# A change to a kernel

A Trainium2 kernel in raw Bass. Each change is traced through the code before it is run; then its result is given, and at the end why.

## The inputs

From the reference program:

~~~python
D_MODEL = 1024
BATCH = 1
SEQ = 256
DEPTH = 2
N_BRANCH = 4
MIX_W = D_MODEL // N_BRANCH
HEAD_DIM = 64
CONV_A_K = 31
NA_HEADS = MIX_W // HEAD_DIM
NA_ROWS = 8
NA_COLS = 16
GRID_W = 64
DIL_HEADS = MIX_W // HEAD_DIM
DIL_PAIRS = ((128, 1), (512, 4), (2048, 16))
SWA_Q_HEADS = MIX_W // HEAD_DIM
SWA_KV_HEADS = SWA_Q_HEADS // 2
SWA_WINDOW = 128
Q_BLOCK = 128
ROPE_THETA = 500000.0
ROPE_DIMS = HEAD_DIM // 4
D_FF = 2816
FFN_CONV_K = 3
EPS = 1e-6
NEG_INF = -1e30
IN_SIZES = (
    N_BRANCH * D_MODEL,
    2 * MIX_W,
    3 * NA_HEADS * HEAD_DIM,
    3 * DIL_HEADS * HEAD_DIM,
    SWA_Q_HEADS * HEAD_DIM,
    2 * SWA_KV_HEADS * HEAD_DIM,
)
N_IN = sum(IN_SIZES)
IN_SPLITS = [int(s) for s in np.cumsum(IN_SIZES)[:-1]]
DEPTH_2 = 1
CHUNK = 128
SSD_INNER = D_MODEL
SSD_HEADDIM = 64
SSD_HEADS = SSD_INNER // SSD_HEADDIM
SSD_GROUPS = 2
SSD_STATE = 128
SSD_CONV = 4
SSD_CONV_DIM = SSD_INNER + 2 * SSD_GROUPS * SSD_STATE
LRU_WIDTH = D_MODEL
LRU_BLOCKS = 4
def setup_inputs(seed=0):
    out = dict(first_inputs(seed))
    for name, value in second_inputs(seed + 1).items():
        if name != "x":
            out[name + "_2"] = value
    return out
def setup_inputs(seed=0):
    import zlib
    import numpy as np
    out = dict(_drawn_inputs(seed))
    spreads = {}
    factors = {'g_mix': 3.23,
     'gate_b': 8.0,
     'a_conv_b': 4.246,
     'a_ln_g': 3.628,
     'a_ln_b': 8.0,
     'na_qn': 8.0,
     'na_kn': 8.0,
     'na_rpb': 3.077,
     'dil_qn': 8.0,
     'dil_kn': 8.0,
     'swa_qn': 8.0,
     'swa_kn': 8.0,
     'swa_sink': 8.0,
     'ffn_conv_b': 4.457,
     'norm_mix_2': 3.556,
     'ssd_conv_b_2': 5.661,
     'ssd_norm_2': 29.068,
     'lru_conv_b_2': 8.386,
     'lru_b_a_2': 35.22,
     'lru_b_i_2': 50.322,
     'norm_ffn_2': 14.743,
     'ffn_conv_b_2': 21.062,
     'norm_final_2': 23.243,
     'ssd_d_2': 64.0}
    for name, (base, spread) in spreads.items():
        noise = np.random.default_rng([zlib.crc32(name.encode()), seed]).standard_normal(out[name].shape)
        drawn = base * np.exp(spread * noise) if base else spread * noise
        out[name] = __import__('jax').numpy.asarray(drawn.astype(out[name].dtype))
    for name, factor in factors.items():
        out[name] = (out[name] * factor).astype(out[name].dtype)
    return out
~~~

## The kernel

This version passes the check below. Parts that the changes do not touch are left out, as marked.

~~~python
from contextlib import ExitStack, contextmanager
import numpy as np
import concourse.bass as bass
from concourse import mybir
F32 = mybir.dt.float32
F32R = mybir.dt.float32r
ALU = mybir.AluOpType
ACT = mybir.ActivationFunctionType
AX = mybir.AxisListType.X
P = 128
T = 256
D = 1024
CH = D // P
# ... lines 14 to 56 left out
HEADS, GROUPS = 16, 2
RET_H = 4
FF2 = 3072 // P
GATED_AT = (41, 81, 97)
AHEAD2 = 121
UNITS2 = CH + SSD_T + 1 + 4 + CH + CH + CH + CH + CH + 3 * 2 * CH + CH + 3 * FF2
W15 = T + T // 2
P2, NP2 = columns([("g_mix", CH), ("g_ffn", CH), ("g_out", CH), ("ssd_conv", 5 * SSD_T), ("dt_bias", 1), ("a_log", 1),
# ... lines 65 to 71 stand in the diff
                   ("dil", 2 * T), ("swa", 2 * T)])
STEP = {}
class Desk:
    def __init__(self, eng, name, per_trip, found):
        self.eng, self.name, self.per_trip, self.found = eng, name, per_trip, found
        self.n, self.loops, self.n_loops, self.last = {}, [], 0, None
# ... lines 78 to 84 left out
    def skip(self, sem, k=1, role="wait"):
        self.n[(sem.name, role)] = self.n.get((sem.name, role), 0) + k * STEP.get(sem.name, 1)
    def next(self, sem, k=1, role="wait"):
        self.skip(sem, k, role)
        return self.value(sem, role)
    def inc(self, sem, k=1):
        self.skip(sem, k, "made")
        self.last = sem
        return k * STEP.get(sem.name, 1)
    def made(self, sem, back=0):
        return self.value(sem, "made", back)
# ... lines 96 to 99 left out
        before = dict(self.n)
# ... lines 101 to 108 left out
def program(nc, t, per_trip, found, blocks=3):
    with ExitStack() as ctx:
        def sb(name, n, dt=F32):
            return ctx.enter_context(nc.sbuf_tensor(name, [P, n], dt))
        def signal(name, step=1):
            sem = ctx.enter_context(nc.semaphore(name))
            STEP[sem.name] = step
            return sem
        raw = [sb(f"raw{s}", D) for s in range(RING)]
        w_hi = [sb(f"w_hi{s}", D, F32R) for s in range(RING)]
        w_lo = [sb(f"w_lo{s}", D, F32R) for s in range(RING)]
        both = sb("both", 2 * CH * T, F32R)
        h_hi, h_lo = (both, 0), (both, 1)
        y_hi, y_lo = sb("y_hi", 2 * CH * T, F32R), sb("y_lo", 2 * CH * T, F32R)
        f_hi, f_lo = sb("f_hi", 2 * T, F32R), sb("f_lo", 2 * T, F32R)
        zero = sb("zero", T, F32R)
        x = sb("x", 2 * D)
        common = sb("common", NK0)
        A1, NA1 = columns([("gates", 4 * CH * T), ("qk", QKT * T), ("v", 2 * VT * P), ("u", 2 * (T + TAPS - 1)),
                           ("conv", 2 * T), ("sg", 2 * T), ("sc", 4 * 2 * T), ("pts", 2 * 2 * T),
                           ("consts", NK1), ("bias", 4 * 2 * T)])
        A2, NA2 = columns([("xb", CH * T), ("r", CH * T), ("i", CH * T), ("qk", CH * T), ("xbc", SSD_T * T),
                           ("xdt", 2 * D), ("cb", GROUPS * W15), ("seg", 3 * W15), ("dt", 2 * T), ("tab", 4 * HEADS),
                           ("merged", CH * T), ("consts", NK2)])
        A2R, _ = columns([("v", 2 * D), ("y", CH * T), ("p", 2 * W15)])
        arena = sb("arena", max(NA1, NA2))
        rows, rstd = sb("rows", T), sb("rstd", T)
        small = sb("small", 64)
        pre = sb("pre", 4 * T)
# ... lines 138 to 142 left out
        def a2(name, lo, n, parts=P, table=A2):
            lo = lo + table[name]
            return arena[0:parts, lo:lo + n] if isinstance(lo, int) else arena[0:parts, bass.ds(lo, n)]
        def ar(name, lo, n, parts=P):
            return a2(name, lo, n, parts, A2R)
        def c2(name, lo, n, parts=P):
            return a2("consts", K2[name] + lo, n, parts)
        def p2(name, lo=0, n=1, parts=P):
# ... lines 151 to 157 stand in the diff
        def gate_home(k, half):
            n, g = MIX_ORDER[k]
            return a1("gates", half * 4 * D + n * D + g * 512, 512)
        def mixed_tokens(half, lo, n):
            return a1("qk", half * D + lo, n)
# ... lines 163 to 177 left out
        def bank(b, lo=0, n=512):
            return psum[:, b * 512 + lo:b * 512 + lo + n]
        def tok(buf, half, lo=0, n=D):
            return buf[:, half * D + lo:half * D + lo + n]
        def slot(s):
            return bank(4 + s, 0, T)
        def turned_chunk(c, lo=0, n=T):
# ... lines 185 to 192 stand in the diff
            return bank(4 + slots[c % 2] if c >= 4 else c % 2, c // 2 % 2 * T + lo, n)
        def merged_tokens(half, lo, n):
            return a2("merged", half * D + lo, n)
# ... lines 196 to 218 left out
        vec, act_own = signal("vec"), signal("act_own")
# ... lines 220 to 237 left out
        consts2_full = signal("consts2_full", 16)
        soft_in, soft_exp, soft_out = signal("soft_in"), signal("soft_exp"), signal("soft_out")
        conv_done, a_ready, at_ready, m2_ready, root_ready, root_out = (
# ... lines 241 to 252 stand in the diff
            signal(n) for n in ("v_ready", "rs_ready", "rp_ready", "ry_ready", "ryf_ready", "rsq_ready"))
        rstat_ready, rsd_ready, rrow_ready, rbc_ready, rn_ready = (
            signal(n) for n in ("rstat_ready", "rsd_ready", "rrow_ready", "rbc_ready", "rn_ready"))
# ... lines 256 to 261 left out
        def _(sp):
            d = Desk(sp, "sp", per_trip, found)
            sp.dma_start(common[:, :], t["common"]).then_inc(loaded, d.inc(loaded))
            for q in range(4):
                sp.dma_start(chunk(pre if q < 2 else arena, 2 * (q % 2), 2).rearrange("p (c t) -> p c t", c=2),
# ... lines 267 to 269 left out
            def load_group(at, u, s):
# ... lines 271 to 274 left out
                lo = part * D // RING
                if n == 2:
                    first, lo = first + part // 2, part % 2 * D // 2
                unit = t["units"][at + first:at + first + step * (n - 1) + 1:step, :, lo:lo + D // n].rearrange("u p c -> p u c")
# ... lines 279 to 299 left out
            for layer in range(DEPTH):
# ... lines 301 to 303 left out
                for u in range(done, mixed):
# ... lines 305 to 307 left out
                    elif u < UNITS_BEFORE:
# ... lines 309 to 355 left out
        def _(pool):
            d = Desk(pool, "pool", per_trip, found)
            def low(s):
                pool.wait_ge(hi_ready, d.next(hi_ready))
                pool.wait_ge(unit_done, d.next(unit_done, 1, "slot"))
                pool.tensor_tensor(w_lo[s][:, 0:D // 2], raw[s][:, 0:D // 2], w_hi[s][:, 0:D // 2].bitcast(F32), ALU.subtract)
                pool.tensor_tensor(w_lo[s][:, D // 2:D], raw[s][:, D // 2:D], w_hi[s][:, D // 2:D].bitcast(F32), ALU.subtract)\
# ... lines 363 to 369 left out
        def _(act):
# ... lines 371 to 376 left out
            def high(n=1):
                for _ in range(n):
# ... lines 379 to 385 left out
                    act.activation(w_hi[s][:, :], raw[s][:, :], ACT.Copy).then_inc(hi_ready, d.inc(hi_ready))
            def root_mean_square(load):
                act.activation(small[:, 57:58], small[:, 60:61], ACT.Sqrt)
                for half in range(2):
# ... lines 390 to 396 left out
                    act.activation(small[:, 6 + half:7 + half], small[:, 9 + 2 * half:10 + 2 * half], ACT.Sqrt, scale=1.0 / D,
# ... lines 398 to 401 left out
                    act.activation(rows[:, half * P:(half + 1) * P], ident, ACT.Copy, scale=small[:, 4 + half:5 + half])\
                        .then_inc(diag_ready, d.inc(diag_ready))
            def norm(load, gain, ahead=0, new_params=False, beside=0):
# ... lines 405 to 408 left out
                for c in range(CH):
# ... lines 410 to 413 left out
                    act.activation(chunk(h_hi, c), turned_chunk(c), ACT.Copy, scale=prm[:, gain + c:gain + c + 1])\
# ... lines 415 to 417 left out
            def copy_low(k):
                src, dst = low_part(k)
                act.activation(dst, src, ACT.Copy).then_inc(low_out, d.inc(low_out))
            def late_norm(gain, spare, first):
# ... lines 422 to 427 left out
                for c in range(CH):
# ... lines 429 to 432 left out
                    act.activation(chunk(h_hi, c), raw_chunk(c, spare), ACT.Copy, scale=prm[:, gain + c:gain + c + 1])\
# ... lines 434 to 442 left out
                act.activation(small[:, 6:7], small[:, 0:1], ACT.Sqrt, scale=1.0 / D, bias=small[:, 60:61])
                act.activation(small[:, 7:8], small[:, 2:3], ACT.Sqrt, scale=1.0 / D, bias=small[:, 3:4])\
# ... lines 445 to 450 left out
                act.activation(rstd[:, :], bank(2, 0, T), ACT.Copy).then_inc(rows_ready, d.inc(rows_ready))
# ... lines 452 to 463 left out
            def turned_scores(h):
                act.wait_ge(pt_ready, d.next(pt_ready))
                act.activation(a1("pts", h * 512, 512), bank(2), ACT.Copy).then_inc(pts_ready, d.inc(pts_ready))
            def y_high(p):
                act.wait_ge(o_ready, d.next(o_ready))
                act.activation(chunk(y_hi, PIECES[p][4]), bank(3, T, T), ACT.Copy).then_inc(yhi_ready, d.inc(yhi_ready))
# ... lines 470 to 472 left out
            for layer in range(DEPTH):
# ... lines 474 to 481 left out
                def save_gate_bias():
                    act.wait_ge(bias_turned, d.next(bias_turned))
                    act.activation(a1("sc", 0, P)[0:4 * CH], bank(0, 0, P)[0:4 * CH], ACT.Copy).then_inc(act_own, d.inc(act_own))
                    act.wait_ge(d.last, d.made(d.last))
                    act.dma_start(gate_rows1[layer].rearrange("(k x) -> k x", x=P), a1("sc", 0, P)[0:4 * CH]).then_inc(bias_saved, d.inc(bias_saved))
                def load_gate_bias(n):
                    if n == 0:
                        act.wait_ge(bias_saved, d.next(bias_saved))
                    rows_of_n = gate_rows1[layer:layer + 1].rearrange("a (c n x) -> a n c x", n=4, x=P)[:, n].broadcast_to([P, CH, P])
                    act.dma_start(a1("gates", n * D, D).rearrange("p (c x) -> p c x", x=P), rows_of_n)\
# ... lines 492 to 499 left out
                def spread_gains():
                    act.wait_ge(gain_out, d.next(gain_out))
                    if layer == 0:
                        act.wait_ge(consts1_full, 16)
                        act.wait_ge(gain_out, d.next(gain_out))
                        act.activation(ck("hstat", 0, 4 * ROPE), bank(2, 6 * HD, 4 * ROPE), ACT.Copy).then_inc(act_own, d.inc(act_own))
                    for k, (first, step, n) in enumerate(((0, 3, 2), (4, 1, 2), (1, 5, 2), (7, 1, 2), (9, 1, 2), (2, 1, 1))):
                        rows_of_two = ck("hsel", 0, QKT * P).rearrange("p (t h d) -> p t h d", h=2, d=HD)[:, first:first + step * (n - 1) + 1:step]
                        row = bank(2, k * HD, HD).unsqueeze(1).unsqueeze(1).broadcast_to([P, n, 2, HD])
                        last = act.activation(rows_of_two, row, ACT.Copy, scale=1.0 if k % 2 else SCALE)
# ... lines 510 to 519 left out
                def queries(g):
                    act.wait_ge(kn_ready, d.next(kn_ready))
                    for half in range(2):
                        lo, n = GROUP_KEYS[g]
                        tiles = slice(0, 4, 3) if lo == 1 else slice(0, 2) if lo else slice(2, 4)
                        last = act.activation(group_tokens(g, half, 0, 512).rearrange("p (t d) -> p t d", d=P)[:, tiles],
                                              group_bank(g, half).rearrange("p (t d) -> p t d", d=P)[:, tiles], ACT.Copy)
                        if GROUP_TILES[g] < 4:
                            last = act.activation(a1("v", (half * VT + VT - 1) * P, P), group_bank(g, half)[:, 3 * P:4 * P], ACT.Copy)
                    last.then_inc(act_free, d.inc(act_free, 2))
                def turned_tiles(b, j, n):
                    act.wait_ge(qt_ready, d.next(qt_ready))
                    act.activation(a1("qk", j * T, n * T), bank(b, 0, n * T), ACT.Copy).then_inc(qk_ready, d.inc(qk_ready))
# ... lines 533 to 549 left out
                for half in range(2):
                    last = act.activation(a1("v", half * VT * P, 4 * P), group_bank(3, half), ACT.Copy)
# ... lines 552 to 563 left out
                for p in range(len(PIECES)):
# ... lines 565 to 570 left out
                    if p == LN_AT + 2:
                        act.wait_ge(var_ready, d.next(var_ready))
                        act.activation(rows[:, :], bank(3, 0, T), ACT.Copy).then_inc(var_out, d.inc(var_out))
# ... lines 574 to 587 left out
                    else:
# ... lines 589 to 593 left out
                        act.activation(chunk(y_hi, 0, 2), a1("sg", 0, 2 * T), ACT.Copy).then_inc(yhi_ready, d.inc(yhi_ready))
# ... lines 595 to 598 left out
                def feed_high(b, *homes):
                    n = T // len(homes)
                    for k, home in enumerate(homes):
                        act.wait_ge(mixf_ready, d.next(mixf_ready))
                        act.activation(f_hi[:, b * T + k * n:b * T + (k + 1) * n], home[:, k * n:(k + 1) * n], ACT.Copy)\
                            .then_inc(fhi_ready, d.inc(fhi_ready))
                def mixed_highs(g, pair):
                    act.wait_ge(mt_ready, d.next(mt_ready))
                    for k in range(4):
                        if k >= 2:
                            act.wait_ge(mlo_ready, d.next(mlo_ready))
                        act.activation(chunk(y_hi, CH + 4 * g + k), mixed_turned(g, pair, k), ACT.Copy, scale=0.5)\
# ... lines 611 to 625 left out
                def middle(j, b, k):
# ... lines 627 to 629 left out
                    act.activation(pre[:, (2 * b + k) * T:(2 * b + k + 1) * T], slot(2 * b + k), ACT.Identity,
                                   scale=at(1), bias=at(3)).then_inc(pre_ready, d.inc(pre_ready))
                def ffn_gate(b):
                    act.wait_ge(cg_ready, d.next(cg_ready))
                    act.activation(pre[:, 2 * b * T:(2 * b + 1) * T], pre[:, 2 * b * T:(2 * b + 1) * T], ACT.Silu)\
# ... lines 635 to 690 left out
                    .then_inc(pre_ready, d.inc(pre_ready))
            def parts_high(buf, c, src, n=1):
                act.activation(chunk(y_hi, buf * CH + c, n), src, ACT.Copy).then_inc(yhi2_ready, d.inc(yhi2_ready))
# ... lines 694 to 700 stand in the diff
                if c and c % 2 == 0:
                    act.wait_ge(conv_done, d.next(conv_done, 2))
                    parts_high(1, c - 2, a2("xb", (c - 2) * T, 2 * T), 2)
            s = take()
            act.activation(a2("dt", 0, T, HEADS), slot(s)[0:HEADS, :], ACT.Identity, bias=p2("dt_bias", 0, 1, HEADS))\
# ... lines 706 to 708 left out
            act.activation(small[0:HEADS, 58:59], p2("a_log", 0, 1, HEADS), ACT.Exp).then_inc(act_own, d.inc(act_own))
            act.wait_ge(d.last, d.made(d.last))
            act.activation(small[0:HEADS, 58:59], small[0:HEADS, 58:59], ACT.Copy, scale=-1.0).then_inc(act_own, d.inc(act_own))
# ... lines 712 to 714 left out
            for c in range(SSD_T):
# ... lines 716 to 723 left out
                    xbc_silu(c - 1)
                if c == 10:
                    act.wait_ge(cum_ready, d.next(cum_ready))
# ... lines 727 to 732 stand in the diff
            xbc_silu(SSD_T - 1)
            def decays(b):
                act.wait_ge(conv_done, d.next(conv_done))
# ... lines 736 to 742 left out
            for b in range(4):
# ... lines 744 to 750 left out
                        .then_inc(act_free, d.inc(act_free))
                    if k % 2:
                        high()
# ... lines 754 to 764 stand in the diff
                    for k in (2 * q, 2 * q + 1):
                        if k >= 2:
                            act.wait_ge(root_out, d.next(root_out))
# ... lines 768 to 770 left out
            def gate_rows(first=False):
# ... lines 772 to 774 left out
                for half in range(2):
                    act.activation(pre[:, half * 512:(half + 1) * 512], bank(4 + next_slot()), ACT.Sigmoid).then_inc(act_out, d.inc(act_out))
            def branch_passes():
                d.skip(unit_done, 4)
                next_slot(), next_slot()
            for c in range(CH + 2):
                if c < CH:
                    act.activation(a2("merged", c * T, T), slot(take()), ACT.Gelu_apprx_tanh).then_inc(act_free, d.inc(act_free))
# ... lines 783 to 791 stand in the diff
                high(4)
                branch_passes()
            for h in range(HEADS):
                act.wait_ge(seg_ready, d.next(seg_ready))
                act.activation(seg(h), seg(h), ACT.Exp).then_inc(dec_ready, d.inc(dec_ready))
                if h % 2 == 0:
# ... lines 798 to 803 stand in the diff
                    act.wait_ge(prod_ready, d.next(prod_ready))
                    act.activation(a2("seg", (c - 1) % 4 * T, T), a2("xbc", (c - 1) * T, T), ACT.Square)\
                        .then_inc(sq_ready, d.inc(sq_ready))
            act.wait_ge(prod_ready, d.next(prod_ready))
            act.activation(a2("seg", (CH - 1) % 4 * T, T), a2("xbc", (CH - 1) * T, T), ACT.Square)\
                .then_inc(sq_ready, d.inc(sq_ready))
            def head_square(h):
                act.wait_ge(ryf_ready, d.next(ryf_ready))
                act.activation(a2("seg", h % 2 * 2 * T, 2 * T), ar("y", 2 * h * T, 2 * T), ACT.Square)\
# ... lines 813 to 815 left out
            for h in range(RET_H):
# ... lines 817 to 824 left out
                if h in (1, 2):
                    for q in (2 * h - 2, 2 * h - 1):
                        act.wait_ge(hf_ready, d.next(hf_ready))
                        act.activation(chunk(y_hi, CH + 2 * q, 2), a2("xbc", 2 * q * T, 2 * T), ACT.Copy)\
                            .then_inc(yhi2_ready, d.inc(yhi2_ready))
            head_square(RET_H - 2)
            def head_high(y):
                act.wait_ge(prod_ready, d.next(prod_ready))
                act.activation(chunk(y_hi, y), ar("y", y * T, T), ACT.Copy).then_inc(yhi2_ready, d.inc(yhi2_ready))
            for part in range(4):
                high()
                if part == 0:
                    head_square(RET_H - 1)
                if part == 2:
                    act.wait_ge(rstat_ready, d.next(rstat_ready))
                    act.activation(rows[:, 0:2 * RET_H], bank(3, 0, 2 * RET_H), ACT.Sqrt, bias=small[:, 60:61])\
# ... lines 841 to 852 left out
            def merged_highs(first):
                pair = next_slot(), next_slot()
                act.wait_ge(mt_ready, d.next(mt_ready))
                for c in range(first, first + 4):
                    if c - first >= 2:
                        act.wait_ge(mlo_ready, d.next(mlo_ready))
                    act.activation(chunk(y_hi, CH + c), merged_turned(pair, c), ACT.Copy).then_inc(mhi_ready, d.inc(mhi_ready))
# ... lines 860 to 882 left out
            def middle(j, b, s):
                act.wait_ge(sum_ready, d.next(sum_ready))
                act.activation(chunk(pre, b), slot(s), ACT.Identity, scale=p2("ffn", j * 4 + 2), bias=p2("ffn", j * 4 + 3))\
                    .then_inc(pre_ready, d.inc(pre_ready))
                d.skip(sum_ready)
            def gelu(b):
                act.wait_ge(cg_ready, d.next(cg_ready))
                act.activation(chunk(pre, b), chunk(pre, b), ACT.Gelu_apprx_tanh)\
# ... lines 891 to 926 left out
            for b in (1, 3):
                act.wait_ge(turned, d.next(turned, 2))
                for c in (b, b + 4):
                    last = act.activation(chunk(result, c), turned_chunk(c), ACT.Copy, scale=p2("g_out", c))
                last.then_inc(result_act, d.inc(result_act))
        @block.tensor
        def _(pe):
# ... lines 934 to 997 left out
            def acc_unit(b, first=False):
                s = unit()
                pe.wait_ge(flo_ready, d.next(flo_ready))
                token_rows(s, f_hi, f_lo, b, 0, first=first)
                token_rows(s, f_hi, f_lo, b, 1, first=first).then_inc(unit_done, d.inc(unit_done))
# ... lines 1003 to 1123 left out
            for layer in range(DEPTH):
# ... lines 1125 to 1230 left out
                def branch_unit(n):
# ... lines 1232 to 1235 left out
                    for half in range(2):
                        for c in range(2):
                            at = (2 * n + c) * T + half * P
                            last = mm3(bank(4 + pair[half]).rearrange("p (u x) -> p u x", u=4), y_hi[:, at:at + P], y_lo[:, at:at + P], hi[:, c], lo[:, c],
                                       c == 0, c == 1)
                    last.then_inc(unit_done, d.inc(unit_done))
                def out_unit(c):
                    s = unit()
                    pe.wait_ge(mlo_ready, d.next(mlo_ready, 4) if c == 0 else d.value(mlo_ready, "wait") if c < 4 else d.next(mlo_ready))
                    token_rows(s, y_hi, y_lo, CH + c, 0, first=(c == 0))
                    token_rows(s, y_hi, y_lo, CH + c, 1, first=(c == 0)).then_inc(unit_done, d.inc(unit_done))
# ... lines 1247 to 1270 left out
                last_two_turning(y_hi, y_lo, 2 * CH - 2, mlo_ready)
                feed_forward(FF1 - 2)
                last_two(f_hi, f_lo, 0, flo_ready)
# ... lines 1274 to 1281 left out
            def turn_rows(at):
                for half in range(2):
                    last = pe.transpose(bank(3, half * HEADS, HEADS), a2("dt", at + half * P, P, HEADS), ident[0:HEADS, 0:HEADS])
# ... lines 1285 to 1287 left out
            for c in range(SSD_T):
# ... lines 1289 to 1292 left out
                if c == 8:
                    pe.wait_ge(consts2_full, d.next(consts2_full))
                    pe.wait_ge(soft_out, d.next(soft_out))
                    sums = bank(2, 0, T)[0:HEADS, :]
                    pe.matmul(sums, a2("tab", 0, HEADS), c2("causal", 0, T), start=True, stop=False)
                    pe.matmul(sums[:, P:T], a2("tab", HEADS, HEADS), c2("causal", T, P), start=False, stop=True)\
                        .then_inc(cum_ready, d.inc(cum_ready))
            y1_hi, y1_lo = y_hi[:, CH * T:2 * CH * T], y_lo[:, CH * T:2 * CH * T]
            pe.wait_ge(acs_ready, d.next(acs_ready))
# ... lines 1302 to 1349 left out
            def branch_columns(first, free=slot_free, between=lambda part: None):
                pe.wait_ge(free, d.next(free, 2))
                pair = next_slot(), next_slot()
                for part in range(4):
                    column_part(lambda c, lo, n: y_hi[:, (first + c) * T + lo:(first + c) * T + lo + n],
# ... lines 1355 to 1357 left out
                linear_unit(h_hi, h_lo, free=slot_free if c < RING else act_free)
            gate_columns(act_free)
            pe.wait_ge(ylo2_ready, d.next(ylo2_ready, CH))
            branch_columns(0, act_free)
# ... lines 1362 to 1375 stand in the diff
                    pe.wait_ge(ys_ready, d.next(ys_ready))
                for h in (2 * k, 2 * k + 1):
                    lo = h % 2 * HD
                    pe.wait_ge(m_ready, d.next(m_ready))
# ... lines 1380 to 1398 stand in the diff
                    last = pe.matmul(bank(0, half, 1), a2("seg", c % 4 * T + half * P, P), ones[:, 0:1],
                                     start=(c == 0 and half == 0), stop=(c == CH - 1 and half == 1), skip_group_check=True)
                return last
            for c in range(CH):
                if c:
                    linear_unit(h_hi, h_lo, free=slot_free if c < RING else act_free)
                if c in (1, 2):
                    pe.wait_ge(ys_ready, d.next(ys_ready))
# ... lines 1407 to 1410 left out
                pe.matmul(bank(1 + c % 3, 0, T), c2("perm", 0, P), a2("qk", c * T, T), start=True, stop=True)\
                    .then_inc(pm2_ready, d.inc(pm2_ready))
            def ret_scores(h):
                kt, qt = RET_H + h, h
# ... lines 1415 to 1417 left out
            def ret_outputs(h):
                pe.wait_ge(rp_ready, d.next(rp_ready))
                pr = ar("p", h % 2 * W15, W15)
                for e in range(2):
                    cv = h * 2 * P + e * P
                    pe.matmul(bank(2, e * T, T), ar("v", cv, P), pr[:, 0:T], start=True, stop=False)
                    last = pe.matmul(bank(2, e * T + P, P), ar("v", D + cv, P), pr[:, T:W15], start=False, stop=True)
                last.then_inc(ry_ready, d.inc(ry_ready))
            def ret_stat(h):
                pe.wait_ge(rsq_ready, d.next(rsq_ready))
                for e in range(2):
                    for half in range(2):
                        last = pe.matmul(bank(3, half * RET_H + h, 1), a2("seg", (h % 2 * 2 + e) * T + half * P, P), c2("hot", h * RET_H + h, 1),
                                         start=(h == 0 and e == 0 and half == 0), stop=(h == RET_H - 1 and e == 1 and half == 1), skip_group_check=True)
                return last
            for h in range(RET_H):
# ... lines 1434 to 1450 left out
            def beside_gates(part):
                if part == 0:
                    ret_stat(RET_H - 2)
                    ret_outputs(RET_H - 1)
                if part == 2:
                    ret_stat(RET_H - 1).then_inc(rstat_ready, d.inc(rstat_ready))
            def beside_branch(part):
                if part == 0:
                    pe.wait_ge(rrow_ready, d.next(rrow_ready))
                    for h in range(RET_H):
                        for half in range(2):
                            last = pe.matmul(bank(1 + h // 2, h % 2 * T + half * P, P), spread_of(half * RET_H + h), ident, start=True, stop=True)
# ... lines 1463 to 1482 left out
            pe.wait_ge(rn_ready, d.next(rn_ready, RET_H))
# ... lines 1484 to 1492 left out
            last_two(f_hi, f_lo, 0, flo_ready)
            turn_norm()
        @block.vector
        def _(dve):
# ... lines 1497 to 1500 left out
            def first_mean(half):
                dve.wait_ge(part_ready, d.next(part_ready))
                dve.tensor_scalar(small[:, 12 + half:13 + half], small[:, 8 + 2 * half:9 + 2 * half], 1.0 / D, EPS, ALU.mult, ALU.add)\
# ... lines 1504 to 1507 left out
            def norm(gain, new_params=False):
# ... lines 1509 to 1511 left out
                for c in range(CH):
                    dve.wait_ge(hhi_ready, d.next(hhi_ready))
                    dve.scalar_tensor_tensor(chunk(h_lo, c), turned_chunk(c), prm[:, gain + c:gain + c + 1], chunk(h_hi, c).bitcast(F32), ALU.mult, ALU.subtract)\
# ... lines 1515 to 1547 left out
            def late_norm(gain, spare):
                def h_low(c):
                    dve.wait_ge(hhi_ready, d.next(hhi_ready))
                    dve.scalar_tensor_tensor(chunk(h_lo, c), raw_chunk(c, spare), prm[:, gain + c:gain + c + 1], chunk(h_hi, c).bitcast(F32), ALU.mult, ALU.subtract)\
# ... lines 1552 to 1559 left out
                dve.tensor_scalar(small[:, 3:4], small[:, 1:2], 1.0 / D, EPS, ALU.mult, ALU.add).then_inc(rest_ready, d.inc(rest_ready))
# ... lines 1561 to 1568 left out
            def product(b, up, gate, homes, freed):
                n = T // len(homes)
                pieces = [(home[:, k * n:(k + 1) * n], slice(k * n, (k + 1) * n)) for k, home in enumerate(homes)]
                for here, part in pieces:
                    dve.tensor_tensor(here, up[:, part], gate[:, part], ALU.mult).then_inc(mixf_ready, d.inc(mixf_ready))
                for here, part in pieces:
                    dve.wait_ge(fhi_ready, d.next(fhi_ready))
                    dve.tensor_tensor(chunk(f_lo, b)[:, part], here, chunk(f_hi, b)[:, part].bitcast(F32), ALU.subtract)\
# ... lines 1577 to 1626 left out
            def y_low(p):
                dve.wait_ge(yhi_ready, d.next(yhi_ready))
                cy = PIECES[p][4]
                dve.tensor_tensor(chunk(y_lo, cy), bank(3, T, T), chunk(y_hi, cy).bitcast(F32), ALU.subtract)\
# ... lines 1631 to 1646 left out
            for layer in range(DEPTH):
# ... lines 1648 to 1723 left out
                for p in range(len(PIECES)):
# ... lines 1725 to 1738 left out
                    else:
                        dve.wait_ge(yhi_ready, d.next(yhi_ready))
                        dve.tensor_tensor(chunk(y_lo, 0, 2), a1("sg", 0, 2 * T), chunk(y_hi, 0, 2).bitcast(F32), ALU.subtract)\
# ... lines 1742 to 1745 left out
                    if p == LN_AT:
                        dve.wait_ge(mean_ready, d.next(mean_ready))
                        for k in range(2):
                            dve.tensor_tensor(a1("conv", k * T, T), a1("conv", k * T, T), bank(3, 0, T), ALU.subtract)\
# ... lines 1750 to 1770 left out
                def mixed_lows(g, pair):
                    for k in range(4):
                        dve.wait_ge(mhi_ready, d.next(mhi_ready))
                        dve.scalar_tensor_tensor(chunk(y_lo, CH + 4 * g + k), mixed_turned(g, pair, k), 0.5, chunk(y_hi, CH + 4 * g + k).bitcast(F32), ALU.mult, ALU.subtract)\
# ... lines 1775 to 1788 left out
                def ffn(j, b, first=False, last=False):
                    at = (lambda k, o: prm[:, bass.ds(j * 8 + (P1["ffn"] + 4 * k + o), 1)])
                    buf = [pre[:, (2 * b + k) * T:(2 * b + k + 1) * T] for k in range(2)]
# ... lines 1792 to 1858 left out
            def softplus_argument():
                dve.wait_ge(turn_ready, d.next(turn_ready))
                dve.tensor_scalar(bank(3, 2 * HEADS, CH), p2("lam", 0, CH), -1.0, None, ALU.mult).then_inc(vec, d.inc(vec))
# ... lines 1862 to 1880 left out
            def softplus_result():
# ... lines 1882 to 1884 left out
                dve.scalar_tensor_tensor(a2("tab", 0, 2 * HEADS), t_at[:, 0:2 * HEADS], 2.0, relu[:, 0:2 * HEADS], ALU.mult, ALU.add)\
                    .then_inc(vec, d.inc(vec))
                dve.scalar_tensor_tensor(small[:, 16:24], t_at[:, 2 * HEADS:NSOFT], 2.0, relu[:, 2 * HEADS:NSOFT], ALU.mult, ALU.add)\
                    .then_inc(soft_out, d.inc(soft_out))
            def parts_low(buf, c, src, n=1):
                dve.wait_ge(yhi2_ready, d.next(yhi2_ready))
                dve.tensor_tensor(chunk(y_lo, buf * CH + c, n), src, chunk(y_hi, buf * CH + c, n).bitcast(F32), ALU.subtract)\
# ... lines 1892 to 1918 left out
            dve.tensor_copy(a2("tab", 2 * HEADS, 2 * HEADS), bank(3, 0, 2 * HEADS)).then_inc(vec, d.inc(vec))
            for b in range(4):
# ... lines 1921 to 1928 left out
                for half in range(2):
                    src = bank(1 - b % 2).rearrange("p (c s h f) -> p s c h f", c=2, s=2, h=2)[:, half]
                    out = a2("xdt", half * D + b * T, T).rearrange("p (c h f) -> p c h f", c=2, h=2)
                    dts = a2("tab", half * HEADS + 4 * b, 4).rearrange("p (c h f) -> p c h f", c=2, h=2)
# ... lines 1933 to 1940 left out
                dve.scalar_tensor_tensor(a2("r", *two), bank(2 + b % 2), 1.0, a2("r", *two), ALU.add, ALU.mult)\
                    .then_inc(m2_ready, d.inc(m2_ready))
            for q in range(4):
# ... lines 1944 to 1951 stand in the diff
                            .then_inc(cbm_ready, d.inc(cbm_ready))
                dve.wait_ge(root_ready, d.next(root_ready))
                dve.tensor_tensor(a2("i", 2 * q * T, 2 * T), bank(2 + q % 2), a2("i", 2 * q * T, 2 * T), ALU.mult)\
# ... lines 1955 to 1975 left out
            def gated_rows(g, pair, first=False, final=False):
                d.skip(unit_done, 4)
                dve.wait_ge(unit_done, d.next(unit_done, 4))
                for half in range(2):
                    here, done = bank(4 + pair[half]), branch_out if half else vec
                    out = merged_tokens(half, g * 512, 512) if first else here
                    dve.tensor_tensor(out, here, pre[:, half * 512:(half + 1) * 512], ALU.mult).then_inc(done, d.inc(done))
# ... lines 1983 to 1996 left out
            for k in range(CH + 2):
                if k >= 2:
                    dve.wait_ge(yh_ready, d.next(yh_ready))
                    c = k - 2
# ... lines 2001 to 2012 stand in the diff
                        dve.tensor_tensor(seg(h), seg(h), a2("cb", h // (HEADS // GROUPS) * W15, W15), ALU.mult)\
                            .then_inc(m_ready, d.inc(m_ready))
                if k % 2 and k < CH:
                    dve.wait_ge(unit_done, d.next(unit_done, 2))
                    for half in range(2):
                        dve.tensor_copy(ar("v", half * D + (k - 1) * P, 2 * P), slot(next_slot()))\
                            .then_inc(slot_free, d.inc(slot_free))
            dve.wait_ge(ys_ready, d.made(ys_ready))
            for c in range(CH):
# ... lines 2022 to 2024 left out
                dve.tensor_tensor(a2("xbc", c * T, T), a2("xbc", c * T, T), chunk(pre, (c + 2) % RING), ALU.mult)\
# ... lines 2026 to 2028 left out
                dve.tensor_tensor(a2("qk", c * T, T), a2("qk", c * T, T), c2("cos", 0, T), ALU.mult)\
                    .then_inc(vec, d.inc(vec))
                dve.tensor_tensor(tmp, bank(1 + c % 3, 0, T), c2("sin", 0, T), ALU.mult)\
# ... lines 2032 to 2038 left out
            for h in range(RET_H):
# ... lines 2040 to 2046 left out
                dve.tensor_tensor(ar("p", h % 2 * W15, W15), bank(1, 0, W15), c2("decay", h * W15, W15), ALU.mult)\
# ... lines 2048 to 2056 left out
                if h in (1, 2):
                    for q in (2 * h - 2, 2 * h - 1):
                        dve.wait_ge(yhi2_ready, d.next(yhi2_ready))
                        dve.tensor_tensor(chunk(y_lo, CH + 2 * q, 2), a2("xbc", 2 * q * T, 2 * T), chunk(y_hi, CH + 2 * q, 2).bitcast(F32), ALU.subtract)\
                            .then_inc(ylo2_ready, d.inc(ylo2_ready))
            ret_copy(RET_H - 1)
            dve.wait_ge(rsd_ready, d.next(rsd_ready))
            dve.reciprocal(rstd[:, 0:2 * RET_H], rows[:, 0:2 * RET_H]).then_inc(rrow_ready, d.inc(rrow_ready))
# ... lines 2065 to 2076 left out
            def merged_lows(first):
                pair = next_slot(), next_slot()
                d.skip(mt_ready)
                for c in range(first, first + 4):
                    dve.wait_ge(mhi_ready, d.next(mhi_ready))
                    dve.tensor_tensor(chunk(y_lo, CH + c), merged_turned(pair, c), chunk(y_hi, CH + c).bitcast(F32), ALU.subtract)\
# ... lines 2083 to 2101 left out
            def ffn2(j, b, first=False, last=False):
# ... lines 2103 to 2110 left out
                shifted_taps(chunk(pre, b), s, "ffn", j, 4, 3, cg_ready)
# ... lines 2112 to 2117 left out
                product(b, slot(up), chunk(pre, b), (low_part(s)[0], low_part(up)[0]) if last else (low_part(up)[0],), 1 if first else 2)
# ... lines 2119 to 2135 left out
def constants():
# ... lines 2137 to 2139 left out
    common[:, K0["ones"]:K0["ones"] + P] = 1.0 / D
# ... lines 2141 to 2166 left out
def cols(w, order):
    w = w[:, order]
    return w.reshape(CH, P, -1, P).transpose(2, 1, 0, 3).reshape(-1, P, D)
def cols_by_two(w, order):
    w = w[:, order]
    return w.reshape(2, CH // 2, P, -1, 2 * P).transpose(3, 0, 2, 1, 4).reshape(-1, P, D)
def rows_of(w):
    return w.reshape(-1, P, D)
# ... lines 2175 to 2185 left out
def block1_layout(a):
# ... lines 2187 to 2194 left out
    for l in range(DEPTH):
# ... lines 2196 to 2202 left out
        wb = a["w_branch"][l].copy().reshape(4, 256, D)
        wb[3] = wb[3][swa_heads]
        wb = wb.reshape(4 * 2, P, CH, P).transpose(2, 1, 0, 3).reshape(CH, P, D)
# ... lines 2206 to 2210 left out
        units.append(np.zeros((PAD1, P, D), np.float32))
# ... lines 2212 to 2224 left out
        put("sink", np.broadcast_to(a["swa_sink"][l], (P, 4)))
# ... lines 2226 to 2233 left out
def constants2():
    k = np.zeros((P, NK2), np.float32)
    part, q = np.arange(P), np.arange(T)
    k[part ^ 1, K2["perm"] + part] = 1.0
    inv = np.float32(1.0) / (np.float32(10000.0) ** np.linspace(0.0, 1.0, 64, dtype=np.float32))
    ang = q.astype(np.float32)[None, :] * inv[part // 2][:, None]
    k[:, K2["cos"]:K2["cos"] + T] = np.cos(ang)
    k[:, K2["sin"]:K2["sin"] + T] = np.sin(ang) * np.where(part % 2, 1, -1)[:, None]
    back = np.concatenate([q[None, :] - part[:, None], (q[None, P:] - part[:, None] - P)], 1)
    k[:, K2["causal"]:K2["causal"] + W15] = back >= 0
    for h in range(RET_H):
# ... lines 2245 to 2306 left out
~~~

## The check

Each version is built for the chip and then run in the instruction-level simulator with its race detector on. The run must end, and the outputs must be finite and agree with the reference within bounds. A version can fail by a data race, a semaphore race, a deadlock, NaN or inf, wrong values, a read of memory that it has not written, or a refusal by the build. The simulator fills memory that was never written with NaN and refuses most reads of bytes that still belong to an earlier tile. The race detector takes semaphore waits and drains, with what follows from them, as order. Queue order serves between TensorE's matmuls and transposes, except in the row-tile case below; on another engine it does not order a compute instruction's write after an earlier compute instruction's read, whatever the distance. It also counts as data races, when nothing orders them, two engines on one PSUM bank and 32-partition quadrant, reads included; two matmuls from different row tiles of one tiling mode into one bank and quadrant; and two Pool instructions in which different Q7 cores both read or both write the same 16 partitions, the cores being counted from each operand's start partition. A wait on an engine's compute instruction covers its earlier compute instructions. Most reads of SBUF or PSUM bytes last written under another tensor's name are refused, padding included.

## Change 1, to the kernel above

~~~diff
--- before.py
+++ after.py
@@ -65,7 +65,7 @@
                    ("ssd_d", CH), ("ssd_g", CH), ("lru_conv", 5 * CH), ("b_a", CH), ("b_i", CH), ("lam", CH),
                    ("ffn", 4 * FF2)])
 K2, NK2 = columns([("perm", P), ("cos", T), ("sin", T), ("causal", W15), ("decay", RET_H * W15),
-                   ("sel", HEADS * P), ("hot", 2 * RET_H * RET_H)])
+                   ("hot", 2 * RET_H * RET_H), ("sel", HEADS * P)])
 NSOFT = 2 * HEADS + CH
 K0, NK0 = columns([("ident", P), ("ones", P), ("ones256", P)])
 K1, NK1 = columns([("hstat", QKT * 2 * QKT), ("hsel", QKT * P), ("perm", P), ("cos", T), ("sin", T),
@@ -151,7 +151,7 @@
             lo = lo + P2[name]
             return prm[0:parts, lo:lo + n] if isinstance(lo, int) else prm[0:parts, bass.ds(lo, n)]
         def seg(h):
-            return a2("seg", h % 4 * W15, W15) if h % 4 < 3 else pre[:, 0:W15]
+            return a2("seg", h % 8 * W15, W15) if h % 8 < 3 else c2("sel", (h % 8 - 3) * W15, W15)
         def ck(name, lo, n, parts=P):
             return arena[0:parts, A1["consts"] + K1[name] + lo:A1["consts"] + K1[name] + lo + n]
         gate_rows1 = nc.dram_tensor("gate_rows1", (DEPTH, 4 * D), F32, kind="Internal").ap()
@@ -185,8 +185,7 @@
             return bank([0, 1, 6, 7][c % 4], c // 4 * T + lo, n)
         def spread_of(col):
             return rstd[:, col:col + 1].to_broadcast([P, P])
-        heads_sel = y_hi[0:HEADS, CH * T:CH * T + HEADS * P]
-        acs_hi, acs_lo = f_hi[0:HEADS, 0:T], f_lo[0:HEADS, 0:T]
+        acs_rows = nc.dram_tensor("acs_rows", (HEADS, T), F32, kind="Internal").ap()
         def low_part(k):
             return bank(4 + k, T, T), a1("sc", k * T, T)
         def raw_chunk(c, slots, lo=0, n=T):
@@ -241,12 +240,12 @@
             signal(n) for n in ("conv_done", "a_ready", "at_ready", "m2_ready", "root_ready", "root_out"))
         row_ready, turn_ready, cum_ready, acs_ready = (signal(n) for n in ("row_ready", "turn_ready", "cum_ready", "acs_ready"))
         xt_ready, xdt_ready = signal("xt_ready"), signal("xdt_ready")
-        sel_ready = signal("sel_ready")
-        acs_hi_ready, acs_lo_ready = signal("acs_hi_ready"), signal("acs_lo_ready")
+        acs_saved = signal("acs_saved", 16)
         srow_ready, sbc_ready = signal("srow_ready"), signal("sbc_ready")
         silu_ready, cb_ready, cbm_ready = (signal(n) for n in ("silu_ready", "cb_ready", "cbm_ready"))
-        seg_bc, seg_ready, dec_ready, m_ready, yh_ready, ys_ready = (
-            signal(n) for n in ("seg_bc", "seg_ready", "dec_ready", "m_ready", "yh_ready", "ys_ready"))
+        seg_full = [signal(f"seg_full{b}", 16) for b in range(4)]
+        seg_ready, dec_ready, m_ready, yh_ready, ys_ready = (
+            signal(n) for n in ("seg_ready", "dec_ready", "m_ready", "yh_ready", "ys_ready"))
         pm2_ready, rot_ready = signal("pm2_ready"), signal("rot_ready")
         act_out, prod_ready, yhi2_ready, ylo2_ready = (signal(n) for n in ("act_out", "prod_ready", "yhi2_ready", "ylo2_ready"))
         v_ready, rs_ready, rp_ready, ry_ready, ryf_ready, rsq_ready = (
@@ -694,7 +693,7 @@
             def load_params2():
                 act.dma_start(prm[:, 0:NP2], t["params2"]).then_inc(params_full, d.inc(params_full))
             norm(load_params2, P2["g_mix"], 1, True)
-            act.dma_start(a2("consts", 0, NK2), t["consts2"]).then_inc(consts2_full, d.inc(consts2_full))
+            act.dma_start(a2("consts", 0, K2["sel"]), t["consts2"][:, 0:K2["sel"]]).then_inc(consts2_full, d.inc(consts2_full))
             act.activation(p2("b_a", 0, 2 * CH), p2("b_a", 0, 2 * CH), ACT.Copy, scale=0.5).then_inc(act_own, d.inc(act_own))
             for c in range(CH):
                 middle_tap(a2("xb", c * T, T), p2("lru_conv", c * 5 + 3), p2("lru_conv", c * 5 + 4))
@@ -727,6 +726,8 @@
                     act.wait_ge(act_own, d.made(act_own))
                     act.activation(a2("dt", T, T, HEADS), bank(2, 0, T)[0:HEADS, :], ACT.Copy, scale=small[0:HEADS, 58:59])\
                         .then_inc(acs_ready, d.inc(acs_ready))
+                    act.wait_ge(acs_ready, d.made(acs_ready))
+                    act.dma_start(acs_rows, a2("dt", T, T, HEADS)).then_inc(acs_saved, d.inc(acs_saved))
             act.wait_ge(soft_out, d.next(soft_out))
             for k, factor in enumerate((-4.0, 4.0)):
                 act.activation(small[:, 24 + CH * k:32 + CH * k], small[:, 16:24], ACT.Copy, scale=factor).then_inc(act_own, d.inc(act_own))
@@ -754,11 +755,15 @@
                 d.skip(unit_done)
                 next_slot()
                 decays(b)
-            act.activation(acs_hi, a2("dt", T, T, HEADS), ACT.Copy).then_inc(acs_hi_ready, d.inc(acs_hi_ready))
+            def load_segments(k):
+                for h in (2 * k, 2 * k + 1):
+                    act.dma_start(seg(h)[:, 0:T], acs_rows[h:h + 1].broadcast_to([P, T])).then_inc(seg_full[k % 4], d.inc(seg_full[k % 4]))
+            act.wait_ge(acs_saved, d.next(acs_saved))
             for q in range(4):
                 high()
                 d.skip(unit_done)
                 next_slot()
+                load_segments(q)
                 if q == 0:
                     act.wait_ge(m2_ready, d.next(m2_ready, 4))
                 if q < 2:
@@ -783,9 +788,6 @@
                 if c >= 2:
                     act.wait_ge(prod_ready, d.next(prod_ready))
                     parts_high(0, c - 2, bank(2 + c % 2, 0, T))
-                if c in (4, 5):
-                    half = slice((c - 4) * D, (c - 3) * D)
-                    act.activation(heads_sel[:, half], c2("sel", 0, HEADS * P, HEADS)[:, half], ACT.Copy).then_inc(sel_ready, d.inc(sel_ready))
             for g in range(2):
                 high(4)
                 gate_rows(first=g == 0)
@@ -798,6 +800,10 @@
                     high()
                     d.skip(unit_done)
                     next_slot()
+                elif 3 <= h < 11:
+                    act.wait_ge(yh_ready, d.next(yh_ready))
+                    load_segments((h + 5) // 2)
+            d.skip(yh_ready, CH - 4)
             for c in range(CH):
                 act.activation(chunk(pre, (c + 2) % RING), slot(take()), ACT.Silu).then_inc(act_free, d.inc(act_free))
                 if c:
@@ -1362,14 +1368,6 @@
             gate_columns()
             branch_columns(0)
             pe.wait_ge(cbm_ready, d.next(cbm_ready, GROUPS))
-            pe.wait_ge(sel_ready, d.next(sel_ready, 2))
-            pe.wait_ge(acs_lo_ready, d.next(acs_lo_ready))
-            def segments(k):
-                for e in range(2):
-                    sel = heads_sel[:, (2 * k + e) * P:(2 * k + e + 1) * P]
-                    pe.matmul(bank(k % 2, e * T, T), sel, acs_hi, start=True, stop=False)
-                    last = pe.matmul(bank(k % 2, e * T, T), sel, acs_lo, start=False, stop=True)
-                last.then_inc(seg_bc, d.inc(seg_bc))
             def ssd_heads(k):
                 b = 2 + k % 2
                 if k >= 2:
@@ -1380,19 +1378,14 @@
                     pe.matmul(psum[lo:lo + HD, b * 512:b * 512 + T], a2("xdt", h * HD, HD), seg(h)[:, 0:T], start=True, stop=False)
                     last = pe.matmul(psum[lo:lo + HD, b * 512 + P:b * 512 + T], a2("xdt", D + h * HD, HD), seg(h)[:, T:W15], start=False, stop=True)
                 last.then_inc(yh_ready, d.inc(yh_ready))
-            segments(0)
             for k in range(CH + 1):
                 if k < CH:
                     value_part(k % 2)
-                if k + 1 < CH:
-                    if k:
-                        pe.wait_ge(seg_ready, d.next(seg_ready, 2))
-                    segments(k + 1)
                 if k == CH:
                     linear_unit(h_hi, h_lo)
                 if k:
                     ssd_heads(k - 1)
-            pe.wait_ge(seg_ready, d.next(seg_ready, 4))
+            d.skip(seg_ready, 2 * CH)
             def ssd_stat(c):
                 pe.wait_ge(sq_ready, d.next(sq_ready))
                 for half in range(2):
@@ -1944,8 +1937,6 @@
                 s = take()
                 dve.tensor_copy(a2("qk", (RING + q) * T, T), slot(s)).then_inc(slot_free, d.inc(slot_free))
                 if q == 2:
-                    dve.wait_ge(acs_hi_ready, d.next(acs_hi_ready))
-                    dve.tensor_tensor(acs_lo, a2("dt", T, T, HEADS), acs_hi.bitcast(F32), ALU.subtract).then_inc(acs_lo_ready, d.inc(acs_lo_ready))
                     for g in range(GROUPS):
                         dve.wait_ge(cb_ready, d.next(cb_ready))
                         dve.tensor_tensor(a2("cb", g * W15, W15), bank(1 - g, 0, W15), c2("causal", 0, W15), ALU.mult)\
@@ -2001,12 +1992,14 @@
                     dve.scalar_tensor_tensor(a2("xbc", c * T, T), a2("xbc", c * T, T), p2("ssd_d", c), bank(2 + c % 2, 0, T), ALU.mult, ALU.add)\
                         .then_inc(ys_ready, d.inc(ys_ready))
                 if k < CH:
-                    dve.wait_ge(seg_bc, d.next(seg_bc))
-                    for e in range(2):
-                        h = 2 * k + e
-                        for half in range(2):
-                            dve.tensor_scalar(seg(h)[:, half * T:half * T + T - half * P], bank(k % 2, e * T + half * P, T - half * P), a2("tab", (2 + half) * HEADS + h, 1), 0.0, ALU.subtract, ALU.min)\
-                                .then_inc(seg_ready if half else vec, d.inc(seg_ready if half else vec))
+                    dve.wait_ge(seg_full[k % 4], d.next(seg_full[k % 4], 2))
+                    for half in (1, 0):
+                        for e in range(2):
+                            h = 2 * k + e
+                            if half == 0:
+                                dve.wait_ge(vec, d.made(vec, 1 - e))
+                            dve.tensor_scalar(seg(h)[:, half * T:half * T + T - half * P], seg(h)[:, half * P:T], a2("tab", (2 + half) * HEADS + h, 1), 0.0, ALU.subtract, ALU.min)\
+                                .then_inc(vec if half else seg_ready, d.inc(vec if half else seg_ready))
                 if 1 <= k <= CH:
                     for h in (2 * k - 2, 2 * k - 1):
                         dve.wait_ge(dec_ready, d.next(dec_ready))
~~~

### Trace

1. Hunks in order.
- K2: `hot` moves before `sel`.
- `seg(h)`: eight slots, three in `a2("seg")` and five in `c2("sel")`; `pre` is no longer used.
- `heads_sel`, `acs_hi` and `acs_lo` go; DRAM `acs_rows` (16, 256) comes.
- Semaphores: `sel_ready`, `acs_hi_ready`, `acs_lo_ready` and `seg_bc` go; `acs_saved` and four `seg_full` come.
- ACT: `consts2` is loaded only up to `K2["sel"]`; `acs_rows` is saved at c == 10; `load_segments(q)` runs for q 0..3; the `heads_sel` copy goes; reloads follow `yh_ready` at odd h.
- PE: the `segments` matmuls into banks 0 and 1 and their waits go; `d.skip(seg_ready, 2 * CH)` is added.
- DVE: `acs_lo` goes; the subtraction reads `seg(h)` in place, half 1 first.

2. Space and indices. The largest `sel` slot is h % 8 = 7, from 4*384 = 1536 to 1920, and `sel` has 16*128 = 2048 columns. The `a2("seg")` slots end at 3*384 = 1152, its exact size. NK2 is unchanged, so the arena does not grow. `hot` is 32 columns, lies before `sel`, and is still covered by `[:, 0:K2["sel"]]`. `perm`, `cos`, `sin`, `causal` and `decay` keep their offsets. The only printed reader of the sel constants is the removed copy.

3. Are the slot bytes written before they are read? The DMA fills `seg(h)[:, 0:T]`. Half 1 reads columns 128..255 and writes 256..383. Half 0 reads and writes 0..255. Exp then reads all 384. Every column has a writer.

4. In-place order on DVE. For k=0, half 1 gives two `vec` increments, N-1 for e=0 and N for e=1. Half 0, e=0 waits for `made(vec, 1)`, which is N-1, so its overwrite of columns 128..255 follows the read. Half 0, e=1 waits for `made(vec, 0)`, which is N, since half 0 increments only `seg_ready`. Both hazards are ordered. ACT waits `seg_ready` once per head; the increment for head h comes after both of its halves, and a wait on a compute instruction covers the earlier compute ones of that engine.

5. DRAM round trip. `a2("dt", T, T, HEADS)` is written with `acs_ready`, ACT waits for `acs_ready` made, and the DMA stores it. `act.wait_ge(acs_saved, d.next(acs_saved))` waits for the full 16 before the first `load_segments`. The Trainium skill's DMA page asks for just such a completion wait before a dependent DMA. The source rows broadcast from DRAM, which may repeat; each destination element is named once. All is fp32, so no cast occurs on the ACT queue.

6. `seg_full` counts. Pair k issues two DMAs on `seg_full[k % 4]`, 32 in all. DVE waits `next(..., 2)`, 32 for k=0..3 and 64 for k=4..7. Could a partial count from a later pair satisfy the 32? Pair 4 is issued only after `yh_ready` 1, which follows DVE's wait at k=0 through `seg_ready`, `dec_ready` and `m_ready`. The 32 therefore means both first DMAs landed, and no semaphore race arises.

7. Slot reuse. The `elif` belongs to `if h % 2 == 0`, so it fires at h = 3, 5, 7, 9 and loads k = 4, 5, 6, 7. Pair 4 overwrites slots 0 and 1 of heads 0 and 1; the wait is `yh_ready` 1, made after `ssd_heads(0)` read them. Pair 7 takes slots 6 and 7 after `yh_ready` 4, the reads of heads 6 and 7. Exp and the `cb` product come before PE through `dec_ready` and `m_ready`. ACT's `yh_ready` total is 4 + skip 4 = 8, the same as PE's increments.

8. Does the new ACT wait close a cycle? At h=3 ACT has done exp 0..3 and two `high()` calls. PE reaches k=1, and `ssd_heads(0)` needs m of heads 0 and 1. DVE gives these at k=1, after `seg_full[1]`, already issued at q=1. At h=5 `yh_ready` 2 needs m of heads 2 and 3, which DVE makes at k=2. At h=7, `ssd_heads(2)` needs DVE k=3, with `seg_full[3]` loaded at q=3. At h=9, `ssd_heads(3)` needs DVE k=4, whose second-round `seg_full[0]` was loaded at h=3. DVE k=5..7 takes the loads issued at h=5, 7 and 9. The chain always moves forward.

9. What did the removed waits carry? Banks 0 and 1: the last old users were the segments, guarded by `seg_ready`. Now the last read there is the `cb` product of DVE, and PE still waits `cbm_ready` for both groups before `ssd_stat` and the rotation write these banks. Banks 2 and 3 keep `ys_ready` and the earlier `ylo2_ready` wait. DVE's read of `tab` at k=0 follows its `tensor_copy` through `m2_ready`, ACT, and `root_ready`. The `cb` read is ordered through DVE to ACT and back by `dec_ready`. The skip of 16 on PE equals the old 12 + 4.

10. The early writes. `load_segments(0)` writes before `act.wait_ge(m2_ready, ...)`, much earlier than DVE first touched `seg` in the old code. Is something still using `a2("seg")` then? The printed b loop uses `xdt`, `tab`, `r` and banks. The softplus scratch `t_at` and `relu` stand in left-out lines, but ACT waits `soft_out` first, and that increment sits on their last printed reader. The conv scratch and `decays` operands are left out. The `sel` columns were already written by the whole `consts2` DMA at an earlier point of the same queue, so block 1 is finished with them, and the old waits before that DMA still precede these.

11. Later use of the slots. The squares go into `a2("seg", (c-1) % 4 * T)` after `prod_ready`; DVE makes it after its last `yh_ready` wait, so all PE reads of heads 8..15 are done. `pre[:, 0:W15]` loses its seg role, which removes hazards with the Silu writes.

12. Operands and budget. `tensor_scalar` has one SBUF tensor and an fp32 `[P, 1]` scalar, both starting at partition 0. The semaphores grow by one net; the total cannot be formed from the page. The arithmetic replaces a split-and-sum by a plain fp32 copy of the same rows, so values should agree at least as closely.

13. Weighing. No printed line gives a fault. The riskiest access is the reload of slots while the heads are in flight, closed by `act.wait_ge(yh_ready, d.next(yh_ready))`; the remaining doubt is an unseen scratch use of `a2("seg")` at the first loads. The forecast is a pass.

Verdict before the run: it passes the check (chance of passing: 77 in 100).

### Result

The version passed the check. It also gave the right result on a Trainium2 chip.

## Why change 1 passed

A near version failed with a data race:

~~~text
RaceCondition: Single-core race (core 0)
WRITE(arena) without proper synchronization with prior op READ(arena) which is DVE instruction #1209, but this WRITE is only synchronized with DVE instructions through #1208.
Prior Instruction I-13275 : DVE TensorScalarPtr wait:S[seg_full0]>=32 out=[dt.float32@arena_set+14336:[[22496, 128], [1, 128]]] in=[dt.float32@arena_set+14208:[[22496, 128], [1, 128]], dt.float32@arena_set+15792:[[22496, 128], [1, 1]], 0] op0=AluOpType.subtract reverse0=False op1=AluOpType.min reverse1=False apply_transpose=False is_tensor_scalar_addr=False is_scalar_tensor_tensor=False is_tensor_tensor_scan=False negate_second_output=False  update:S[vec]++1
[cut]
~~~

From that version to this one:

~~~diff
--- before.py
+++ after.py
@@ -1994,7 +1994,9 @@
                 if k < CH:
                     dve.wait_ge(seg_full[k % 4], d.next(seg_full[k % 4], 2))
-                    for e in range(2):
-                        h = 2 * k + e
-                        for half in (1, 0):
+                    for half in (1, 0):
+                        for e in range(2):
+                            h = 2 * k + e
+                            if half == 0:
+                                dve.wait_ge(vec, d.made(vec, 1 - e))
                             dve.tensor_scalar(seg(h)[:, half * T:half * T + T - half * P], seg(h)[:, half * P:T], a2("tab", (2 + half) * HEADS + h, 1), 0.0, ALU.subtract, ALU.min)\
                                 .then_inc(vec if half else seg_ready, d.inc(vec if half else seg_ready))
~~~

The easiest place to break is the in-place shift on DVE. For each head, half 1 reads `seg(h)[:, 128:256]` and writes columns 256 to 383. Half 0 then overwrites columns 0 to 255, including the 128 just read.

The check's stated rule decides the case: on an engine other than TensorE, queue order does not order a compute instruction's write after an earlier compute instruction's read.

The near version ran `for half in (1, 0)` inside the head loop with no wait. Its message names the prior read #1209: 128 columns at +14208, output at +14336, waiting for `seg_full0` at 32. That is head 0, half 1. The unordered write is cut off; it is likely head 0, half 0, the next DVE operation.

This version issues half 1 of both heads first, then runs `dve.wait_ge(vec, d.made(vec, 1 - e))` before each half 0. With N as the latest `vec` count, e=0 waits for N-1 and e=1 for N, because half 0 increments only `seg_ready`. Each wait is the increment of the same head's read.

The refills of the slots are held by ACT's `yh_ready` wait, and the DRAM rows by the `acs_saved` wait. The near version was not run on a chip.

The trace in hindsight. The forecast was right. Step 4 decided it: it found the read of columns 128 to 255, the overwrite, and the exact `vec` values N-1 and N. Step 13 ranked the slot reload as riskiest, while the near version broke at the hazard of step 4.

Recounted: reloads at h = 3, 5, 7, 9 bring pairs 4 to 7, `yh_ready` totals 4 + 4 = 8, the PE skip of 16 equals 12 + 4, and semaphores grow by 5 - 4 = 1. 

Step 10 rested on left-out lines for the conv scratch and the `decays` operands. The passing run settles that doubt for the check, and also the unformed semaphore total of step 12.

To carry over. When a DVE step is changed to work in place, so that a later instruction overwrites columns an earlier DVE instruction reads, check for a wait on that reader's increment or on a later DVE compute instruction's, or an explicit drain, and count which increment the value names.
